# A change to a kernel

A Trainium2 kernel in raw Bass. Each change is traced through the code before it is run; then its result is given, and at the end why.

## The inputs

From the reference program:

~~~python
D_MODEL = 1024
BATCH = 1
SEQ = 128
DEPTH = 2
DEC_BATCH = 1
DEC_SEQ = 128
PAST_LEN = 128
GRID_W = 64
N_MIXERS = 2
N_CONV_LAYERS = (DEPTH + 1) // 2
N_ATTN_LAYERS = DEPTH // 2
CONV_WIDTH = 31
CONV_PAD = CONV_WIDTH // 2
N_HEADS = 16
N_KV_HEADS = 4
HEAD_DIM = 64
GQA_GROUP = N_HEADS // N_KV_HEADS
ATTN_WIDTH = N_HEADS * HEAD_DIM
WINDOW = 128
BAND_BLOCK = WINDOW
ROPE_THETA = 10000.0
ROPE_PAIRS = HEAD_DIM // 4
N_EXPERTS = 64
N_EXPERT_GROUPS = 8
TOPK_GROUPS = 4
TOP_K = 8
D_EXPERT = 256
D_SHARED = 256
ROUTED_SCALE = 2.5
MOE_BLOCK = 128
NORM_EPS = 1e-6
N_ADA = 6
kernel_name = 'hybrid_conv_swa_moe_diffusion_step'
_drawn_inputs = setup_inputs
def setup_inputs(seed: int = 0) -> dict:
    key = jax.random.key(seed)
    ks = jax.random.split(key, 32)
    f32 = jnp.float32
    D = D_MODEL
    nrm = lambda k, shape, s: jax.random.normal(k, shape, f32) * s
    return {
        'x_prompt': nrm(ks[0], (BATCH, SEQ, D), 1.0),
        'x_sample': nrm(ks[1], (DEC_BATCH, DEC_SEQ, D), 1.0),
        'cache_k': nrm(ks[2], (DEC_BATCH, N_ATTN_LAYERS, PAST_LEN, N_KV_HEADS, HEAD_DIM), 1.0),
        'cache_v': nrm(ks[3], (DEC_BATCH, N_ATTN_LAYERS, PAST_LEN, N_KV_HEADS, HEAD_DIM), 1.0),
        'c': nrm(ks[4], (DEC_BATCH, D), 1.0),
        'c_ctx': nrm(ks[5], (D,), 1.0),
        'ada_w': nrm(ks[6], (DEPTH, D, N_ADA * D), 0.5 * D ** -0.5),
        'ada_b': nrm(ks[7], (DEPTH, N_ADA * D), 0.02),
        'norm_mix': 1.0 + nrm(ks[8], (DEPTH, D), 0.01),
        'norm_ffn': 1.0 + nrm(ks[9], (DEPTH, D), 0.01),
        'conv_w1': nrm(ks[10], (N_CONV_LAYERS, D, 2 * D), D ** -0.5),
        'conv_b1': nrm(ks[11], (N_CONV_LAYERS, 2 * D), 0.02),
        'conv_dw': nrm(ks[12], (N_CONV_LAYERS, CONV_WIDTH, D), CONV_WIDTH ** -0.5),
        'conv_dw_b': nrm(ks[13], (N_CONV_LAYERS, D), 0.02),
        'conv_norm': 1.0 + nrm(ks[14], (N_CONV_LAYERS, D), 0.01),
        'conv_w2': nrm(ks[15], (N_CONV_LAYERS, D, D), D ** -0.5),
        'conv_b2': nrm(ks[16], (N_CONV_LAYERS, D), 0.02),
        'attn_wqkv': nrm(ks[17], (N_ATTN_LAYERS, D, ATTN_WIDTH + 2 * N_KV_HEADS * HEAD_DIM), D ** -0.5),
        'attn_q_norm': 1.0 + nrm(ks[18], (N_ATTN_LAYERS, HEAD_DIM), 0.01),
        'attn_k_norm': 1.0 + nrm(ks[19], (N_ATTN_LAYERS, HEAD_DIM), 0.01),
        'attn_sink': nrm(ks[20], (N_ATTN_LAYERS, N_HEADS), 0.5),
        'attn_wo': nrm(ks[21], (N_ATTN_LAYERS, ATTN_WIDTH, D), ATTN_WIDTH ** -0.5),
        'router_w': nrm(ks[22], (DEPTH, D, N_EXPERTS), D ** -0.5),
        'router_bias': nrm(ks[23], (DEPTH, N_EXPERTS), 0.01),
        'exp_w_gate': nrm(ks[24], (DEPTH, N_EXPERTS, D, D_EXPERT), D ** -0.5),
        'exp_w_up': nrm(ks[25], (DEPTH, N_EXPERTS, D, D_EXPERT), D ** -0.5),
        'exp_w_down': nrm(ks[26], (DEPTH, N_EXPERTS, D_EXPERT, D), D_EXPERT ** -0.5),
        'sh_w_gate': nrm(ks[27], (DEPTH, D, D_SHARED), D ** -0.5),
        'sh_w_up': nrm(ks[28], (DEPTH, D, D_SHARED), D ** -0.5),
        'sh_w_down': nrm(ks[29], (DEPTH, D_SHARED, D), D_SHARED ** -0.5),
    }
def setup_inputs(seed=0):
    import zlib
    import numpy as np
    out = dict(_drawn_inputs(seed))
    spreads = {}
    factors = {'norm_mix': 3.822, 'attn_q_norm': 6.73, 'attn_k_norm': 5.151, 'attn_sink': 6.447}
    for name, (base, spread) in spreads.items():
        noise = np.random.default_rng([zlib.crc32(name.encode()), seed]).standard_normal(out[name].shape)
        drawn = base * np.exp(spread * noise) if base else spread * noise
        out[name] = __import__('jax').numpy.asarray(drawn.astype(out[name].dtype))
    for name, factor in factors.items():
        out[name] = (out[name] * factor).astype(out[name].dtype)
    return out
~~~

## The kernel

This version passes the check below. Parts that the changes do not touch are left out, as marked.

~~~python
from contextlib import ExitStack
import concourse.bass as bass
from concourse import mybir
F32 = mybir.dt.float32
F32R = mybir.dt.float32r
BF16 = mybir.dt.bfloat16
I32 = mybir.dt.int32
ALU = mybir.AluOpType
ACT = mybir.ActivationFunctionType
AX_X = mybir.AxisListType.X
P = 128
D = 1024
KC = D // P
T = 128
G = 2
TT = G * T
L = 2
NADA = 6
TAPS = 31
PAD = TAPS // 2
NH, NKV, HD = 16, 4, 64
QG = NH // NKV
QKVW = (NH + 2 * NKV) * HD
NE, NGRP, TOPG, TOPK = 64, 8, 4, 8
EPG = NE // NGRP
DE = 256
FC = DE // P
ROUTED_SCALE = 2.5
EPS = 1e-6
SLOTS = 64
PAIRS = NE // 2
SPAN = 40
HALF = SLOTS // 2
AWAY, FAR = 1024.0, 16384.0
OVF_PAIRS = (3 * TT * TOPK // (SPAN + 2 * HALF + 1) + 3) // 4 * 2
MAXOVF = 2 * OVF_PAIRS
BIG = 1e30
EW = 3 * D * DE // P
N_DEEP = (PAIRS - 5) // 3
N_LOOP6 = (PAIRS - 8) // 6
TRIOS = (PAIRS + 1) // 3
STEPS = ((0, 2), (2, 5), (5, 8))
PLACES = (tuple((k, 8 + k, 16 + k) for k in range(8)),
          ((2, 4, 6), (1, 3, 5), (8, 11, 14), (0, 12, 24), (7, 10, 13), (16, 19, 22), (17, 20, 23), (9, 15, 21)))
N_PLACES = 25
TURN = P + 4
UNIT = 2 * D
N_UNITS = L * 3 * KC
EARLY = 4 * KC
def unit_slot(u):
    if u < KC:
        return u if u < 6 else u + 9
    if u < 3 * KC:
        return (u - KC) % 6
    if u < EARLY:
        return 6 + u - 3 * KC
    v = u - EARLY
    if v < 9:
        return 6 + v if v < 6 else 8 + v
    return v - 3 if v < 15 else 14
def unit_before(u):
    return next((v for v in range(u - 1, -1, -1) if unit_slot(v) == unit_slot(u)), None)
def unit_loads(u):
    return sum(unit_slot(v) == unit_slot(u) for v in range(u + 1))
POOL_CHUNKS, DVE_CHUNKS = (1, 4, 6), (0, 2, 3, 5, 7)
SUM_ORDER = (0, 1, 2, 3, 4, 5, 7, 6)
GATES_WITHIN = {0: (20, 1), 3: (4, 4), 5: (12, 6)}
W1_PART = (0, 0, 1, 1, 2, 2, 2, 2)
V_DW, V_B1, V_DWB, V_CN, V_B2, V_MIX, V_FFN, V_ADA = 0, 248, 264, 272, 280, 288, 304, 320
V_W = V_ADA + L * NADA * KC
C_ID, C_ONE, C_U, C_IOTA, C_TRI, C_COS, C_SIN = 0, 128, 256, 384, 448, 512, 576
C_W = 640
def build_kernel(nc, x_prompt, x_sample, cache_k, cache_v, c, c_ctx, ada_w, ada_b, norm_mix, norm_ffn,
                 conv_w1, conv_b1, conv_dw, conv_dw_b, conv_norm, conv_w2, conv_b2,
                 attn_wqkv, attn_q_norm, attn_k_norm, attn_sink, attn_wo,
                 router_w, router_bias, exp_w_gate, exp_w_up, exp_w_down,
                 sh_w_gate, sh_w_up, sh_w_down, consts, y_prompt, y_sample, new_k, new_v):
    with ExitStack() as ctx:
        def sb(name, shape, dt=F32):
            return ctx.enter_context(nc.sbuf_tensor(name, shape, dt))
        def sem(name):
            return ctx.enter_context(nc.semaphore(name))
        cst = sb("cst", [P, C_W])
        ident = cst[:, C_ID:C_ID + P]
        ones = cst[:, C_ONE:C_ONE + P]
        iota = cst[:, C_IOTA:C_IOTA + SLOTS]
        tri = cst[:, C_TRI:C_TRI + 64]
        cosT = cst[:, C_COS:C_COS + 32]
        sinT = cst[:, C_SIN:C_SIN + 32]
        ubf = sb("ubf", [P, 2, P], BF16)
        yT_at = nc.sbuf_base
        yT = sb("yT", [P, KC, TT])
        hT_at = nc.sbuf_base
        hT = sb("hT", [P, KC, TT])
        hb_at = nc.sbuf_base
        hb = sb("hb", [P, 3072])
        rstd_at = nc.sbuf_base
        rstd = sb("rstd", [P, TT])
        epsc = sb("epsc", [P, 1])
        spare = sb("spare", [P, 2])
# ... lines 101 to 130 left out
        S = sb("S", [P, 12288])
        W_at = nc.sbuf_base
        W = sb("W", [P, 4880])
        def rounded(name, shape, at, word):
            return nc.alloc_sbuf_tensor_at(name, shape, F32R, offset=at + 4 * word)
# ... lines 136 to 152 left out
        def ada_unit(u):
            slot = unit_slot(u)
            if slot < 6:
                return ada[:, slot, :]
            return ada_late[:, slot - 6, :] if slot < 14 else ada_last[:, slot - 14, :]
# ... lines 158 to 161 left out
        def gate_of(w):
            return w[:, 0:2048].rearrange("p (k f) -> p k f", k=KC)
        def up_of(w):
            return w[:, 2048:4096].rearrange("p (k f) -> p k f", k=KC)
        def gate_up_of(w):
            return w[:, 0:4096].rearrange("p (h k f) -> p k h f", h=2, k=KC)
        def down_of(w):
            return w[:, 4096:6144].rearrange("p (j n) -> p j n", j=FC)
        xg = nc.alloc_sbuf_tensor_at("xg", [P, N_PLACES, 2 * SLOTS], F32,
                                     offset=hT_at - 4 * (N_PLACES * 2 * SLOTS - KC * TT))[:, :, :]
        y_kept = nc.dram_tensor("y_kept", [L, P, KC * TT], F32).ap()
        y_back = hb[:, 0:KC * TT].rearrange("p (k t) -> p k t", k=KC)
        shh = W[:, 2688:3712].rearrange("p (j t) -> p j t", j=4)
        hid = vec[:, 0:DE]
# ... lines 176 to 190 left out
        arows = W[:, 3712:3840]
        hb_f = hb[:, :]
        sq = hb_f[:, 0:2048].rearrange("p (k t) -> p k t", k=KC)
        sgt = hb_f[:, 2048:2560].rearrange("p (b t) -> p b t", b=2)
        tmp2 = sgt
        odd = hb_f[:, 2560:2816]
        addend = [[sq[:, k, :] for k in range(KC)]] * 2 + [
            [W[:, k * G * (T + 2 * PAD):k * G * (T + 2 * PAD) + TT] for k in range(5)] + [W[:, 4608:4608 + TT]]]
        def product(c, j):
            if j == 0:
                return dwo[:, POOL_CHUNKS[c], :]
            if j == 1:
                return rstd[:, :] if c == 1 else hb_f[:, 2816:3072]
            return addend[c][(j - 2) % len(addend[c])]
        def additions(c, j):
            return (TAPS - 1) * c + j - 1
        arow = hT[:, 0:6, :].rearrange("p k t -> p (k t)").rearrange("p (b n) -> p b n", b=3)
        arow_late = W[:, 3840:4352]
        def ada_row(e):
            if e == 0:
                return hb_f[:, 2048:2560]
            return arow[:, e, :] if e < 3 else arow_late
        xtok = ring_f[:, 16384:16384 + 2048].rearrange("p (g n) -> p g n", g=G)
        ytok = ring_f[:, 0:2048].rearrange("p (g n) -> p g n", g=G)
        B0 = 2 * EW
        qkv = ring_f[:, B0:B0 + 3072].rearrange("p (g n) -> p g n", g=G)
        otok = ring_f[:, B0 + 3072:B0 + 5120].rearrange("p (g n) -> p g n", g=G)
        vctx = ring_f[:, B0 + 5120:B0 + 5376]
        kctx = ring_f[:, B0 + 5376:B0 + 5632]
        stat = ring_f[:, B0 + 5632:B0 + 5888]
        sq_sum = hb_f[:, 2048:2304]
        asq = hb_f[:, 512:3072].rearrange("p (g n) -> p g n", g=G)
        prob = hb_f[:, 512:2560].rearrange("p (b h s) -> p b h s", b=2, h=QG)
        oT = hT
        HEADS = [(1, j) for j in range(NKV)] + [(0, j) for j in range(NKV)]
        qTt = W[:, 0:2048].rearrange("p (c t) -> p c t", c=KC)
        kTt = W[:, 2048:2816].rearrange("p (c t) -> p c t", c=2)
        probT = W[:, 2816:3840].rearrange("p (b n) -> p b n", b=2)
        def half_of(part, h):
            return ypart[:, part, 512 - 512 * h:1024 - 512 * h]
        def by_row(bank):
            return bank[:, :].rearrange("p (m k) -> p k m", k=KC)
        ps = [ctx.enter_context(nc.psum_tensor(f"ps{i}", [P, 512], F32)) for i in range(8)]
        PG, PT, PGU, PY = ps[0], ps[1], ps[2], ps[3]
        CB = ps[3:7]
        AB = [ps[4], ps[5], ps[6], ps[3]]
        acc = ps[4:8]
        SHARED = [ps[4][:, 0:TT], ps[4][:, TT:2 * TT], ps[5][:, 0:TT], ps[6][:, 0:TT]]
        dve_step, act_step = sem("dve_step"), sem("act_step")
        ld_const, ld_x, ld_cond = sem("ld_const"), sem("ld_x"), sem("ld_cond")
        ld_rows, ld_small = sem("ld_rows"), sem("ld_small")
        rows_tr, rows_in = sem("rows_tr"), sem("rows_in")
        ld_ada = [sem(f"ld_ada{i}") for i in range(17)]
        ld_w1 = [sem(f"ld_w1_{i}") for i in range(3)]
        ld_w2, ld_kv, ld_wo = sem("ld_w2"), sem("ld_kv"), sem("ld_wo")
# ... lines 246 to 250 left out
        x_tr, x_in = sem("x_tr"), sem("x_in")
        sq_ready, sq_added, ss_ready, root_ready = sem("sq_ready"), sem("sq_added"), sem("ss_ready"), sem("root_ready")
        nr_ready, h_ready = sem("nr_ready"), [sem("h_ready_prompt"), sem("h_ready_latent")]
        cv_u, cv_gate, cv_in, cv_out = sem("cv_u"), sem("cv_gate"), sem("cv_in"), sem("cv_out")
        cv_product, cv_added = sem("cv_product"), sem("cv_added")
        cn_scaled, cn_ready = sem("cn_scaled"), sem("cn_ready")
        pj_out, pj_bias, pj_done = sem("pj_out"), sem("pj_bias"), sem("pj_done")
# ... lines 258 to 290 left out
        N_SMALL = 2 * L + 3
        block = ctx.enter_context(nc.Block())
        @block.sync
        def _(sp):
            sp.dma_start(cst[:, :], consts).then_inc(ld_const, 16)
            def load_ada(units):
                for u in units:
                    l, b, k = u // (3 * KC), u // KC % 3, u % KC
                    if unit_before(u) is not None:
                        sp.wait_ge(ada_used, unit_before(u) + 1)
                    rows = ada_w[l].rearrange("(p k) n -> k p n", k=KC)
                    sp.dma_start(ada_unit(u), rows[k, :, b * UNIT:(b + 1) * UNIT]
                                 ).then_inc(ld_ada[unit_slot(u)], 16)
            def load_weights(l, e, w, part, loaded):
                if part == "gu":
                    sp.dma_start(w[:, 0:2048], exp_w_gate[l, e].rearrange("(p k) f -> p (k f)", k=KC)
                                 ).then_inc(loaded, 16)
                    sp.dma_start(w[:, 2048:4096], exp_w_up[l, e].rearrange("(p k) f -> p (k f)", k=KC)
                                 ).then_inc(loaded, 16)
                else:
                    sp.dma_start(w[:, 4096:6144], exp_w_down[l, e].rearrange("(p j) n -> p (j n)", j=FC)
                                 ).then_inc(loaded, 16)
            def load_expert(l, e, s, part):
                load_weights(l, e, ring[:, s, :], part, ld_gu[l][s] if part == "gu" else ld_dn[l][s])
            def load_extra(l, b):
                for part, loaded in (("gu", ld_gu_x), ("dn", ld_dn_x)):
                    load_weights(l, 4 + b, extra[b], part, loaded[l][b])
            def expert_of(src, l, e):
                return src[l, e:e + 1] if type(e) is int else src[l, bass.ds(e, 1)]
# ... lines 320 to 332 left out
            def keep_y(l):
                sp.wait_ge(pj_done, KC * (l + 1))
                sp.dma_start(y_kept[l], yT[:, :, :].rearrange("p k t -> p (k t)")).then_inc(y_moved, 16)
            def load_shared(l):
                sp.dma_start(gate_of(shw), sh_w_gate[l].rearrange("(k p) f -> p k f", p=P)).then_inc(ld_sh, 16)
                sp.dma_start(up_of(shw), sh_w_up[l].rearrange("(k p) f -> p k f", p=P)).then_inc(ld_sh, 16)
                sp.dma_start(down_of(shw), sh_w_down[l].rearrange("(j p) n -> p j n", p=P)).then_inc(ld_sh, 16)
            sp.dma_start(xtok[:, 0, :], x_prompt[0]).then_inc(ld_x, 16)
            sp.dma_start(xtok[:, 1, :], x_sample[0]).then_inc(ld_x, 16)
            def load_w1(part, first, last):
                for h in range(2):
                    sp.dma_start(w1[:, :, h * D + first * P:h * D + last * P],
                                 conv_w1[0].rearrange("(k p) n -> p k n", p=P)[:, :, h * D + first * P:h * D + last * P]
                                 ).then_inc(ld_w1[part], 16)
# ... lines 347 to 351 left out
            def load_small(dst, src):
                sp.dma_start(dst, src).then_inc(ld_small, 16)
# ... lines 354 to 359 left out
            for l in range(L):
# ... lines 361 to 406 left out
                def load_pair(i, half, gu_before, dn_before, load):
                    sp.wait_ge(pe_gu[l], gu_before)
                    for b in range(2):
                        load(l, 2 * i + b, 2 * half + b, "gu")
                    sp.wait_ge(pe_dn[l], dn_before)
                    for b in range(2):
                        load(l, 2 * i + b, 2 * half + b, "dn")
# ... lines 414 to 420 left out
                def overflow_pair(it, half):
                    e = [sp.value_load(table[0:1, bass.ds(4 * it + 2 * half + b + 1, 1)],
                                       min_val=0, max_val=NE - 1) for b in range(2)]
                    sp.wait_ge(pe_gu[l], 2 * it + half + PAIRS - 1)
                    for b in range(2):
                        load_expert_at(l, e[b], 2 * (1 + half) + b, "gu")
                    sp.wait_ge(pe_dn[l], 4 * it + 2 * half + 2 * PAIRS - 2)
                    for b in range(2):
                        load_expert_at(l, e[b], 2 * (1 + half) + b, "dn")
# ... lines 430 to 439 left out
                sp.wait_ge(y_moved, 32 * l + 16)
                sp.dma_start(hb[:, 0:KC * TT], y_kept[l]).then_inc(y_moved, 16)
                if l == 0:
                    sp.wait_ge(pe_dn[0], 2 * PAIRS - 8)
# ... lines 444 to 446 left out
                    for n, (first, last) in enumerate(((0, 512), (512, QKVW))):
                        sp.dma_start(wqkv[:, :, first:last],
                                     attn_wqkv[0, :, first:last].rearrange("(k p) n -> p k n", p=P)
                                     ).then_inc(ld_qkv[n], 16)
                    load_ada(range(EARLY + 8, EARLY + 9))
            for h in range(2):
                for g, y in enumerate((y_prompt, y_sample)):
                    if 2 * h + g < 3:
                        sp.wait_ge(y_out, 2 * h + g + 1)
# ... lines 456 to 460 left out
        def _(pe):
            def ada_products(units, bank):
                for u in units:
                    k, slot = u % KC, unit_slot(u)
                    pe.wait_ge(ld_ada[slot], 16 * unit_loads(u))
                    for j in range(4):
                        mm = pe.matmul(bank[32 * j:32 * j + 32, :], scT[:, k, :], ada_unit(u)[:, j * 512:(j + 1) * 512],
                                       start=(k == 0), stop=(k == KC - 1))
                    mm.then_inc(ada_used, 1)
            def ada_transposes(e, bank):
                pe.wait_ge(ada_rows, e + 1)
                for q in range(4):
                    mm = pe.transpose(bank[:, q * P:(q + 1) * P], ada_row(e)[:, q * P:(q + 1) * P], ident)
                mm.then_inc(ada_cols, 1)
            def sum_squares(n, bank, first=0, last=KC):
                for i in range(first, last):
                    k = SUM_ORDER[i] if n == 2 else i
                    pe.wait_ge(sq_ready, KC * (n - 1) + i + 1)
                    mm = pe.matmul(ps[bank][:, 0:TT], ones, sq[:, k, :], start=(i == 0), stop=(i == KC - 1))
                if last == KC:
                    mm.then_inc(ss_ready, 1)
            def project(w, x, ready, per, loaded, banks):
                pe.wait_ge(loaded, 16)
                for b in range(4):
                    for h in range(2):
                        for k in range(KC):
                            if b == h == 0:
                                pe.wait_ge(ready, k // per + 1)
                            mm = pe.matmul(banks[b][:, h * TT:(h + 1) * TT],
                                           w[:, k, (2 * b + h) * P:(2 * b + h + 1) * P],
                                           x[:, k, :], start=(k == 0), stop=(k == KC - 1))
                    mm.then_inc(pj_out, 1)
            pe.wait_ge(ld_const, 16)
            pe.wait_ge(ld_x, 32)
            for b in range(4):
                for h in range(2):
                    for g in range(G):
                        mm = pe.transpose(ps[3 + b][:, (2 * h + g) * T:(2 * h + g + 1) * T],
                                          xtok[:, g, (2 * b + h) * P:(2 * b + h + 1) * P], ident)
                mm.then_inc(x_tr, 1)
            pe.wait_ge(cond_ready, 1)
            ada_products(range(2), ps[0])
            sum_squares(1, 7)
            ada_products(range(2, KC - 1), ps[0])
            pe.wait_ge(ld_rows, 128)
            for cc in range(KC):
                pe.transpose(ps[1][:, cc * TAPS:(cc + 1) * TAPS], dwrow[0:TAPS, cc * P:(cc + 1) * P],
                             ident[0:TAPS, 0:TAPS])
            pe.transpose(ps[1][:, V_B1:V_ADA], crow[0:9 * KC, :], ident[0:9 * KC, 0:9 * KC])
            pe.transpose(ps[1][:, V_ADA:V_W], arows[0:L * NADA * KC, :], ident[0:L * NADA * KC, 0:L * NADA * KC]
                         ).then_inc(rows_tr, 1)
            ada_products(range(KC - 1, KC), ps[0])
            ada_transposes(0, ps[0])
            for l in range(L):
                if l == 1:
                    ada_products(range(EARLY, EARLY + 6), ps[2])
                    pe.wait_ge(sq_added, KC - 1)
                    pe.matmul(ps[0][:, 0:TT], ones, sq_sum, start=True, stop=True).then_inc(ss_ready, 1)
                    ada_products(range(EARLY + 6, EARLY + 8), ps[2])
                if l == 0:
                    def conv_input(n):
                        if n >= 4:
                            pe.wait_ge(cv_in, n - 3)
                        pe.wait_ge(ld_w1[W1_PART[n]], 32)
                        for h in range(2):
                            for k in range(KC):
                                if n == h == 0:
                                    for g in range(G):
                                        pe.wait_ge(h_ready[g], k + 1)
                                mm = pe.matmul(ps[3 + n % 4][:, h * TT:(h + 1) * TT],
                                               w1[:, k, h * D + n * P:h * D + (n + 1) * P],
                                               hT[:, k, :], start=(k == 0), stop=(k == KC - 1))
                        mm.then_inc(cv_u, 1)
                    conv_input(0)
                    pe.wait_ge(rows_in, 1)
                    for n in range(1, KC):
                        conv_input(n)
                        if 4 <= n < 7:
                            ada_products(range(KC + 2 * n - 8, KC + 2 * n - 6), ps[1])
                    ada_products(range(2 * KC - 2, 2 * KC), ps[1])
                    ada_products(range(2 * KC, 2 * KC + 4), ps[2])
                    sum_squares(2, 7, 0, 6)
                    ada_transposes(1, ps[1])
                    sum_squares(2, 7, 6, KC)
                    ada_products(range(2 * KC + 4, 3 * KC), ps[2])
                    project(w2, dwo, cn_ready, 1, ld_w2, CB)
                    ada_transposes(2, ps[2])
                    ada_products(range(3 * KC, 3 * KC + 4), ps[0])
                else:
                    def qkv_product(g, n):
                        for k in range(KC):
                            if n == 0:
                                pe.wait_ge(h_ready[g], 2 * KC + k + 1)
                            if g == 1 and n < 2 and k == 0:
                                pe.wait_ge(ld_qkv[n], 16)
                            mm = pe.matmul(ps[3 * g + n][:, :], hT[:, k, g * T:(g + 1) * T],
                                           wqkv[:, k, n * 512:(n + 1) * 512], start=(k == 0), stop=(k == KC - 1))
                        mm.then_inc(at_qkv, 1)
                    def qk_transposes(g, banks):
                        pe.wait_ge(at_nrm, 2 - g)
                        for b, bank in enumerate(banks):
                            for q in range(4 if b < 2 else 2):
                                mm = pe.transpose(bank[:, q * P:(q + 1) * P],
                                                  qkv[:, g, b * 512 + q * P:b * 512 + (q + 1) * P], ident)
                            mm.then_inc(at_tr, 1)
# ... lines 566 to 577 left out
                    def at_scores(m):
# ... lines 579 to 587 left out
                        for q in range(QG):
                            for b in range(2):
                                j = HEADS[2 * m + b][1]
                                mm = pe.matmul(ps[2 * b + q // 2][:, (q % 2) * 256:(q % 2) * 256 + keys],
                                               qTt[HD * b:HD * b + HD, (j // 2) * QG + q, g * T:(g + 1) * T],
                                               kTt[HD * b:HD * b + HD, j // 2, k0:k0 + keys], start=True, stop=True)
                        mm.then_inc(at_s, 1)
                    def at_transposes(i):
                        nk = 1 + HEADS[i][0]
                        pe.wait_ge(at_exp, i + 1)
                        if i == 2:
                            pe.wait_ge(at_trc, 7)
                        for kk in range(nk):
                            for q in range(QG):
                                mm = pe.transpose(ps[4 + kk][:, q * T:(q + 1) * T],
                                                  prob[:, i % 2, q, kk * T:(kk + 1) * T], ident)
                        mm.then_inc(at_pt, 1)
# ... lines 605 to 620 left out
                    at_scores(0)
                    ada_products(range(EARLY + 9, EARLY + 12), ps[7])
                    for i in range(G * NKV):
                        at_transposes(i)
                        if i % 2 == 0 and i + 2 < G * NKV:
                            at_scores(i // 2 + 1)
                        if i % 2 == 1:
                            ada_products([EARLY + 12 + i // 2], ps[7])
                        at_values(i)
                        if i == 1:
                            pe.wait_ge(at_on, 2)
                            qk_transposes(0, [ps[4], ps[5], ps[6]])
                    pe.wait_ge(at_on, G * NKV)
                    for b in range(4):
                        for h in range(2):
                            for g in range(G):
                                mm = pe.transpose(
                                    ps[b][:, (2 * h + g) * T:(2 * h + g + 1) * T],
                                    otok[:, g, (2 * b + h) * P:(2 * b + h + 1) * P], ident)
                        mm.then_inc(at_ot, 1)
                    ada_transposes(5, ps[7])
                    project(wo, oT, at_otc, 2, ld_wo, AB)
                if l == 1:
                    pe.wait_ge(mod_ready, 6)
                sum_squares(3 if l == 0 else 5, 7)
                if l == 0:
                    ada_products(range(3 * KC + 4, EARLY), ps[0])
                pe.wait_ge(root_ready, 3 if l == 0 else 5)
                for k in range(KC):
                    for g in range(G):
                        pe.wait_ge(h_ready[g], (2 * l + 1) * KC + k + 1)
                        mm = pe.matmul(ps[7][64 * g:64 * g + 64, 0:T], rw[:, l, k, :], hT[:, k, g * T:(g + 1) * T],
                                       start=(k == 0), stop=(k == KC - 1))
                mm.then_inc(rt_logits, 1)
                if l == 0:
                    pe.wait_ge(ada_rows, 4)
                for g in range(G):
                    for h in range(2):
                        for k in range(4):
                            mm = pe.transpose(ps[2 * g + h][:, k * P:(k + 1) * P],
                                              hT[:, 4 * h + k, g * T:(g + 1) * T], ident)
                        mm.then_inc(ht_tr, 1)
                        if g == h == 0:
                            pe.wait_ge(rt_rows, l + 1)
                            pe.transpose(ps[7][:, 2 * P:2 * P + 2 * NE], logits, ident).then_inc(rt_turned, 1)
                pe.wait_ge(ld_sh, 48 * (l + 1))
                def shared_hidden(i):
                    w = gate_of(shw) if i < 2 else up_of(shw)
                    for k in range(KC):
                        mm = pe.matmul(SHARED[i], w[:, k, (i % 2) * P:(i % 2 + 1) * P],
                                       hT[:, k, :], start=(k == 0), stop=(k == KC - 1))
                    return mm
# ... lines 673 to 676 left out
                pe.wait_ge(rt_sel, l + 1)
                pe.matmul(ps[7][:, 0:NE], ubf[:, 0, :], selb[:, 0, :], start=True, stop=True)
                pe.matmul(ps[7][:, NE:2 * NE], ubf[:, 0, :], selb[:, 1, :], start=True, stop=True)
                pe.matmul(ps[7][:, 2 * NE:3 * NE], ubf[:, 1, :], selb[:, 0, :], start=True, stop=True)
                for g in range(G):
                    mm = pe.matmul(ps[7][0:NE, 3 * NE + 2 * g:3 * NE + 2 * g + 2], selb[:, g, :], ubf[:, 1, 0:2],
                                   start=True, stop=True)
                mm.then_inc(rt_rank, 1)
                shared_hidden(2).then_inc(sh_up, 1)
                pe.wait_ge(rt_nov, l + 1)
                pe.matmul(ps[7][:, 0:NE], novb[:, :], ubf[0:NE, 0, 0:NE], start=True, stop=True)
                pe.matmul(ps[7][0:NE, NE:NE + 2], ubf[0:NE, 0, 0:NE], novb[:, 0:2], start=True, stop=True)
                mm = pe.matmul(ps[7][0:1, 2 * NE:2 * NE + 2], ubf[0:NE, 1, 0:1], novb[:, 0:2], start=True, stop=True)
                mm.then_inc(rt_pos, 1)
                if l == 0:
# ... lines 692 to 694 left out
                pe.matmul(ps[7][0:1, 0:MAXOVF], ubf[0:NE, 1, 0:1], ovl[:, :],
                          start=True, stop=True).then_inc(rt_tab, 1)
                def shared_down():
                    pe.wait_ge(rt_table, l + 1)
                    for j in range(FC):
                        for n, k in enumerate((6, 7, 0, 1, 2, 3, 4, 5)):
                            if n == 0 or j == 0 and k == 4:
                                pe.wait_ge(sh_hid, 2 * l + 1 + (n != 0 or j != 0))
                            mm = pe.matmul(acc[k // 2][:, (k % 2) * TT:(k % 2 + 1) * TT],
                                           down_of(shw)[:, j, k * P:(k + 1) * P],
                                           shh[:, 2 + j, :], start=(k % 2 == 0 and j == 0), stop=False,
                                           skip_group_check=True)
                    mm.then_inc(sh_done, 1)
                def spanned(v, g):
                    at = 0 if g == 0 else SLOTS - SPAN
                    return v.rearrange("p (e s) -> p e s", s=SLOTS)[:, :, at:at + SPAN]
                def gather(buffer, k, bank):
                    for n, (g, part) in enumerate((g, part) for g in range(G) for part in range(2)):
                        held = h_hi[:, g, k, :] if part == 0 else h_lo[g][:, k, :]
                        mm = pe.matmul(spanned(bank[:, 0:6 * SLOTS], g), held, spanned(hot[buffer][:, g, :], g),
                                       start=(n == 0), stop=(n == 2 * 2 - 1), skip_group_check=True)
                    mm.then_inc(pe_gather[l], 1)
                def gather_next(t, buffer, k, bank):
                    if k == 0:
                        pe.wait_ge(dve_g[l], t + 2)
                    pe.wait_ge(act_xg[l], KC * (t + 1) + (k if bank is PG else k - 1))
                    gather(buffer, k, bank)
                def weights_of(half):
                    if half == 2:
                        return extra, ld_gu_x[l], ld_dn_x[l]
                    return ([ring[:, 2 * half + b, :] for b in range(2)], ld_gu[l][2 * half:2 * half + 2],
                            ld_dn[l][2 * half:2 * half + 2])
# ... lines 727 to 740 left out
                def combine_t(i, buffer, m):
                    pe.wait_ge(dve_w[l], i + 1)
                    for g in range(G):
                        o = 512 - TT - 4 + P * g
                        mm = pe.matmul(PT[:, o:o + TURN], hot[buffer][:, g, 2 * SLOTS * m:2 * SLOTS * (m + 1)],
                                       turn[g], start=(g == 0), stop=(g == G - 1), skip_group_check=True)
                    mm.then_inc(pe_ct[l], 1)
                def hidden_t(i):
                    pe.wait_ge(dve_h[l], i + 1)
                    pe.wait_ge(dve_c[l], i + 1)
                    for j in range(FC):
                        mm = pe.transpose(PT[:, j * P:(j + 1) * P],
                                          hid.rearrange("p (m j) -> p j m", j=FC)[:, j, :], ident)
                    mm.then_inc(pe_ht[l], 1)
# ... lines 755 to 768 left out
                def combine(i, par):
                    for n, k in enumerate((4, 5, 6, 7, 0, 1, 2, 3)):
                        if n % 4 == 0:
                            pe.wait_ge(dve_ylo[l], 2 * i + 1 + n // 4)
                        for part in range(2):
                            pe.matmul(acc[k // 2][:, (k % 2) * TT:(k % 2 + 1) * TT], ypart[:, part, k * P:(k + 1) * P],
                                      comb[:, par, :], start=False, stop=False, skip_group_check=True)
# ... lines 776 to 828 left out
                with pe.If(nov > 2):
                    overflow_pair(0, 1)
                    with pe.If(nov > 4):
                        with pe.Fori(1, OVF_PAIRS // 2) as it:
                            for par in range(2):
                                with pe.If(nov > 4 * it + 2 * par):
                                    overflow_pair(it, par)
                pe.matmul(PG[:, 0:2], ones, ones[:, 0:2], start=True, stop=True).then_inc(moe_done, 1)
            for h in range(2):
                for k in range(4 * h, 4 * h + 4):
# ... lines 839 to 845 left out
        def _(act):
            steps = [0]
            def step(ins):
                steps[0] += 1
                ins.then_inc(act_step, 1)
                act.wait_ge(act_step, steps[0])
            def cols(v):
                return v.rearrange("(p k) -> p k", k=KC)
            def rows(v):
                return v.rearrange("(c p) -> c p", p=P)
# ... lines 856 to 872 left out
            def ada_copy(e, bank):
                act.wait_ge(ada_used, KC * (e + 1))
                act.activation(ada_row(e), bank[:, :], ACT.Copy).then_inc(ada_rows, 1)
            def load_table(function):
                act.activation(spare[:, 1:2], spare[:, 0:1], function)
            def squares(src, n, ready, value, bank=7):
                load_table(ACT.Sqrt)
                for k in range(KC):
                    act.wait_ge(ready, value(k))
                    act.activation(sq[:, k, :], src[:, k, :], ACT.Square).then_inc(sq_ready, 1)
                act.wait_ge(ss_ready, n)
                act.activation(rstd[:, :], ps[bank][:, 0:TT], ACT.Sqrt, bias=epsc[:, 0:1], scale=1.0 / D
                               ).then_inc(root_ready, 1)
            def affine(l, which):
                act.wait_ge(mod_ready, 3 * l + (1 if which == 0 else 3))
                for k in range(KC):
                    act.wait_ge(nr_ready, (2 * l + which) * KC + k + 1)
                    v = hT[:, k, 0:T]
                    act.activation(v, v, ACT.Identity, scale=modA[:, l, which, 0, k:k + 1],
                                   bias=mod[:, l, 0, 3 * which * KC + k:3 * which * KC + k + 1]
                                   ).then_inc(h_ready[0], 1)
            for l in range(L):
# ... lines 895 to 901 left out
                if l == 0:
                    def products(c, first, last):
                        n = POOL_CHUNKS[c]
                        act.wait_ge(cv_in, n + 1)
                        for j in range(first, last):
# ... lines 907 to 923 left out
                            ins.then_inc(cv_product, 1)
                    def conv_squares(first, last):
                        for k in SUM_ORDER[first:last]:
                            if k in POOL_CHUNKS:
                                act.wait_ge(cv_added, (TAPS - 1) * (POOL_CHUNKS.index(k) + 1))
                            else:
                                act.wait_ge(cv_out, DVE_CHUNKS.index(k) + 1)
                            act.activation(sq[:, k, :], dwo[:, k, :], ACT.Square).then_inc(sq_ready, 1)
                    for n in range(KC):
                        act.wait_ge(cv_u, n + 1)
# ... lines 934 to 959 left out
                    conv_squares(6, KC)
                    act.wait_ge(ss_ready, 2)
                    act.activation(rstd[:, :], ps[7][:, 0:TT], ACT.Sqrt, bias=epsc[:, 0:1], scale=1.0 / D
                                   ).then_inc(root_ready, 1)
# ... lines 964 to 975 left out
                else:
                    def qkv_copies(g, products):
                        for n in products:
                            act.wait_ge(at_qkv, 3 * (1 - g) + n + 1)
                            dst, src = qkv[:, g, n * 512:(n + 1) * 512], ps[3 * g + n][:, :]
                            if n < 2:
                                dst = dst.rearrange("p (q o d) -> p q o d", o=2, q=QG)
                                src = src.rearrange("p (o q d) -> p q o d", o=2, q=QG)
                            act.activation(dst, src, ACT.Copy).then_inc(at_part, 1)
                    def qk_roots(n, first, last):
                        act.wait_ge(at_qk, n)
                        act.activation(stat[:, first:last], stat[:, first:last], ACT.Sqrt,
                                       bias=epsc[:, 0:1], scale=1.0 / HD).then_inc(at_root, 1)
                    def qk_copies(g, banks):
                        for b, bank in enumerate(banks):
                            act.wait_ge(at_tr, 3 * (1 - g) + b + 2)
                            if b < 2:
                                act.activation(qTt[:, 4 * b:4 * b + 4, g * T:(g + 1) * T],
                                               bank[:, :].rearrange("p (c t) -> p c t", c=4), ACT.Copy
                                               ).then_inc(at_trc, 1)
                            else:
                                act.activation(kTt[:, :, g * T:(g + 1) * T],
                                               bank[:, 0:256].rearrange("p (c t) -> p c t", c=2), ACT.Copy
                                               ).then_inc(at_trc, 1)
# ... lines 1000 to 1051 left out
                def gathered(n, places, k, bank, pairs=3):
                    act.wait_ge(pe_gather[l], n + 1)
                    first, second, third = places[k]
                    blocks = xg[:, first:first + (pairs - 1) * (second - first) + 1:second - first, :]
                    act.activation(blocks, bank[:, 0:2 * SLOTS * pairs].rearrange("p (m s) -> p m s", m=pairs), ACT.Copy
                                   ).then_inc(act_xg[l], 1)
                def silu(i):
                    act.wait_ge(pe_gu[l], i + 1)
                    act.activation(silu_h, PGU[:, 0:DE], ACT.Silu).then_inc(act_silu[l], 1)
                def y_parts(i):
                    for h, bank in enumerate((PGU, PY)):
                        act.wait_ge(pe_dn[l], 2 * i + 1 + h)
                        act.activation(half_of(0, h), bank[:, :], ACT.Copy).then_inc(act_yhi[l], 1)
                def pair(i, c, t):
                    silu(i)
                    steps = range(*STEPS[c % 3]) if c < 3 * (TRIOS - 1) else ()
                    for k in steps:
                        gathered(KC * (t + 1) + k, PLACES[(c // 3 + 1) % 2], k, PY if k == steps[-1] else PG)
                    y_parts(i)
# ... lines 1071 to 1082 left out
                def overflow_pair(it, par):
                    i = 2 * it + par + PAIRS
                    for k in range(KC):
                        gathered(KC * (TRIOS + 2 * it + par - 1) + k, PLACES[0], k, PG, pairs=1)
                    silu(i)
                    y_parts(i)
                with act.If(nov > 2):
                    overflow_pair(0, 1)
                    with act.If(nov > 4):
                        with act.Fori(1, OVF_PAIRS // 2) as it:
                            for par in range(2):
                                with act.If(nov > 4 * it + 2 * par):
                                    overflow_pair(it, par)
            for h in range(2):
                for g in range(G if h == 0 else 1):
                    act.wait_ge(y_tr, 2 * h + g + 1)
                    act.activation(ytok[:, g, 512 * h:512 * h + 512], ps[2 * g + h][:, :], ACT.Copy
                                   ).then_inc(y_out, 1)
        @block.gpsimd
        def _(pool):
            for c in range(len(POOL_CHUNKS)):
                for j in range(2, TAPS):
                    pool.wait_ge(cv_product, TAPS * c + j + 1)
                    if j >= 4:
                        pool.wait_ge(cv_added, additions(c, j - 2))
                    o = product(c, j % 2)
                    pool.tensor_tensor(o, o, product(c, j), ALU.add).then_inc(cv_added, 1)
                pool.wait_ge(cv_added, additions(c, TAPS - 1))
                pool.tensor_tensor(product(c, 0), product(c, 0), product(c, 1), ALU.add).then_inc(cv_added, 1)
            for k in range(1, KC):
                pool.wait_ge(sq_ready, 3 * KC + k + 1)
                if k > 1:
                    pool.wait_ge(sq_added, k - 1)
                pool.tensor_tensor(sq_sum, sq[:, 0, :] if k == 1 else sq_sum, sq[:, k, :], ALU.add).then_inc(sq_added, 1)
        @block.vector
        def _(dve):
            steps = [0]
            def step(ins):
                steps[0] += 1
                ins.then_inc(dve_step, 1)
                dve.wait_ge(dve_step, steps[0])
            dve.memset(spare[:, 0:1], 1.0)
            dve.memset(epsc[:, :], EPS)
            dve.memset(scT[:, :, 2:32], 0.0).then_inc(cond_zero, 1)
            dve.wait_ge(ld_const, 16)
            dve.tensor_copy(ubf[:, 0, :], cst[:, C_U:C_U + P])
            dve.tensor_copy(ubf[:, 1, :], ones)
            dve.memset(upad[:, :, :, 0:PAD], 0.0)
            dve.memset(upad[:, :, :, PAD + T:], 0.0)
            def ada_finish(e, bank):
                l, b = divmod(e, 3)
                dve.wait_ge(ada_cols, e + 1)
                for cd in range(2):
                    src = bank[:, :].rearrange("p (q j r) -> p j q r", q=4, j=4)[:, :, :, cd]
                    ins = dve.tensor_tensor(
                        mod[:, l, cd, 16 * b:16 * b + 16].rearrange("p (j q) -> p j q", j=4), src,
                        adab[:, l, 2 * b:2 * b + 2, :].rearrange("p s (j q) -> p (s j) q", j=2), ALU.add)
                if b != 1:
# ... lines 1141 to 1147 left out
            def affine(l, which, k):
                dve.wait_ge(nr_ready, (2 * l + which) * KC + k + 1)
                v = hT[:, k, T:2 * T]
                dve.tensor_scalar(v, v, modA[:, l, which, 1, k:k + 1],
                                  mod[:, l, 1, 3 * which * KC + k:3 * which * KC + k + 1],
                                  ALU.mult, ALU.add).then_inc(h_ready[1], 1)
# ... lines 1154 to 1174 left out
            for l in range(L):
                normalise(l, 0)
                if l == 0:
                    def gated(n):
                        dve.wait_ge(cv_gate, n + 1)
                        dve.scalar_tensor_tensor(
                            upad[:, n, :, PAD:PAD + T], ps[3 + n % 4][:, 0:TT].rearrange("p (g t) -> p g t", g=G),
                            cch[:, 0, n:n + 1], sgt[:, n % 2, :].rearrange("p (g t) -> p g t", g=G),
                            ALU.add, ALU.mult).then_inc(cv_in, 1)
                    def convolve(cc):
                        outs = [ps[0][:, o * TT:(o + 1) * TT].rearrange("p (g t) -> p g t", g=G) for o in range(2)]
                        for j in range(TAPS):
                            o, x, tap = outs[j % 2], upad[:, cc, :, j:j + T], dwc[:, cc, j:j + 1]
# ... lines 1188 to 1285 left out
                    def prob_copies(i):
                        dve.wait_ge(at_pt, i + 1)
                        for kk in range(1 + HEADS[i][0]):
                            ins = dve.tensor_copy(probT[:, kk, :], ps[4 + kk][:, :])
                        ins.then_inc(at_ptc, 1)
                    def outputs(i):
                        g, j = HEADS[i]
                        step(dve.tensor_tensor(stat[:, 72 + 4 * i:76 + 4 * i], stat[:, 72 + 4 * i:76 + 4 * i],
                                               stat[:, 112 + 4 * i:116 + 4 * i], ALU.add))
                        step(dve.reciprocal(stat[:, 72 + 4 * i:76 + 4 * i], stat[:, 72 + 4 * i:76 + 4 * i]))
                        dve.wait_ge(at_o, i + 1)
                        dve.tensor_tensor(
                            otok[:, g, 4 * j * HD:4 * (j + 1) * HD].rearrange("p (h d) -> p h d", h=QG),
                            ps[6][:, 0:QG * HD].rearrange("p (h d) -> p h d", h=QG),
                            stat[:, 72 + 4 * i:76 + 4 * i, None].to_broadcast([P, QG, HD]), ALU.mult
                        ).then_inc(at_on, 1)
# ... lines 1302 to 1388 left out
                step(dve.tensor_reduce(novc[:, 4:5], novc[:, 8:12], AX_X, ALU.add))
                dve.tensor_scalar(novb[:, :], ones[0:NE, :], novc[:, 4:5], None, ALU.mult).then_inc(rt_nov, 1)
                for i in range(4):
                    g, h = divmod(i, 2)
# ... lines 1393 to 1397 left out
                def shared_half(j):
                    dve.wait_ge(sh_silu, l + 1)
                    dve.wait_ge(sh_up, 2 * l + j + 1)
                    dve.tensor_tensor(shh[:, 2 + j, :], shh[:, j, :], SHARED[2 + j], ALU.mult).then_inc(sh_hid, 1)
# ... lines 1402 to 1411 left out
                def column(values, e):
                    return values[:, e:e + 1] if type(e) is int else values[:, bass.ds(e, 1)]
                def one_hots(t, buffer):
                    for n in range(6):
                        for g in range(G):
                            ins = dve.tensor_scalar(hot[buffer][:, g, SLOTS * n:SLOTS * (n + 1)], iota,
                                                    column(rank[:, g, :], 6 * t + n), None, ALU.is_equal)
                    ins.then_inc(dve_g[l], 1)
                def slot_weights(i):
                    src = wt2[:, :, :, 2 * i:2 * i + 2] if type(i) is int else wt2[:, :, :, bass.ds(2 * i, 2)]
                    dve.tensor_copy(wst, src).then_inc(dve_w[l], 1)
                def combine_copy(i, par):
                    dve.wait_ge(pe_ct[l], i + 1)
                    for g in range(G):
                        o = 512 - TT - 4 + TURN * g
                        dve.tensor_copy(comb[:, par, g * T:(g + 1) * T], PT[:, o:o + T])
                    for b in range(2):
                        ins = dve.tensor_reduce(
                            wslot[64 * b:64 * b + 64, par:par + 1],
                            PT[64 * b:64 * b + 64, 384 - 4:384].rearrange("p (s b) -> p b s", b=2)[:, b, :], AX_X, ALU.add)
                    ins.then_inc(dve_c[l], 1)
                def hidden(i, par):
                    dve.wait_ge(act_silu[l], i + 1)
                    dve.wait_ge(dve_c[l], i + 1)
                    dve.scalar_tensor_tensor(hid, silu_h, wslot[:, par:par + 1], PGU[:, DE:2 * DE],
                                             ALU.mult, ALU.mult).then_inc(dve_h[l], 1)
                def hidden_copy(i):
                    dve.wait_ge(pe_ht[l], i + 1)
                    dve.tensor_copy(hidT.rearrange("p j s -> p (j s)"), PT[:, 0:256]).then_inc(dve_ht[l], 1)
                def y_rest(i):
                    for h, bank in enumerate((PGU, PY)):
                        dve.wait_ge(act_yhi[l], 2 * i + 1 + h)
                        dve.tensor_tensor(half_of(1, h), bank[:, :], half_of(0, h), ALU.subtract
                                          ).then_inc(dve_ylo[l], 1)
# ... lines 1446 to 1466 left out
                def overflow_experts(j):
                    return [dve.value_load(table[0:1, bass.ds(2 * j + b + 1, 1)], min_val=0, max_val=NE - 1)
                            for b in range(2)]
# ... lines 1470 to 1485 left out
                def overflow_weights(j):
                    for b, e in enumerate(overflow_experts(j)):
                        ins = dve.tensor_copy(wst[:, :, :, b:b + 1], wt2[:, :, :, bass.ds(e, 1)])
                    ins.then_inc(dve_w[l], 1)
                def pair(i, c, t):
                    if c == PAIRS - 1:
                        overflow_weights(0)
                    elif c < PAIRS - 1:
                        slot_weights(i + 1)
                    if c % 3 == 2 and c < 3 * (TRIOS - 2):
                        one_hots(t + 2, c // 3 % 2)
                    hidden(i, c % 2)
                    hidden_copy(i)
                    if c < PAIRS:
                        combine_copy(i + 1, 1 - c % 2)
                    y_rest(i)
# ... lines 1502 to 1516 left out
                def overflow_pair(it, par):
                    i = 2 * it + par + PAIRS
                    overflow_weights(2 * it + par)
                    overflow_hot(2 * it + par)
                    combine_copy(i, par)
                    hidden(i, par)
                    hidden_copy(i)
                    y_rest(i)
# ... lines 1525 to 1557 left out
_INS = ['x_prompt', 'x_sample', 'cache_k', 'cache_v', 'c', 'c_ctx', 'ada_w', 'ada_b', 'norm_mix', 'norm_ffn',
# ... lines 1559 to 1561 left out
_OUTS = [(1, T, D), (1, T, D), (1, 1, T, NKV, HD), (1, 1, T, NKV, HD)]
def kernel(**inputs):
# ... lines 1564 to 1569 left out
    for name in _INS:
        a = _np.ascontiguousarray(inputs[name])
        arrays[f"in_{name}_dram"] = a
        args.append(nc.dram_tensor(f"in_{name}_dram", a.shape, _mybir.dt.from_np(a.dtype), kind="ExternalInput").ap())
    a = shape_constants()
    arrays["in_consts_dram"] = a
    args.append(nc.dram_tensor("in_consts_dram", a.shape, F32, kind="ExternalInput").ap())
    for i, shape in enumerate(_OUTS):
        args.append(nc.dram_tensor(f"out_{i}_dram", shape, F32, kind="ExternalOutput").ap())
# ... lines 1579 to 1582 left out
~~~

## The check

Each version is built for the chip and then run in the instruction-level simulator with its race detector on. The run must end, and the outputs must be finite and agree with the reference within bounds. A version can fail by a data race, a semaphore race, a deadlock, NaN or inf, wrong values, a read of memory that it has not written, or a refusal by the build. The simulator fills memory that was never written with NaN and refuses most reads of bytes that still belong to an earlier tile.

## Change 1, to the kernel above

~~~diff
--- before.py
+++ after.py
@@ -65,6 +65,8 @@
 POOL_CHUNKS, DVE_CHUNKS = (1, 4, 6), (0, 2, 3, 5, 7)
 SUM_ORDER = (0, 1, 2, 3, 4, 5, 7, 6)
 GATES_WITHIN = {0: (20, 1), 3: (4, 4), 5: (12, 6)}
+SQ_POOL = 6
+SQ_ADDED = (SQ_POOL - 1, SQ_POOL + KC - 2, 2 * SQ_POOL + KC - 3)
 W1_PART = (0, 0, 1, 1, 2, 2, 2, 2)
 V_DW, V_B1, V_DWB, V_CN, V_B2, V_MIX, V_FFN, V_ADA = 0, 248, 264, 272, 280, 288, 304, 320
 V_W = V_ADA + L * NADA * KC
@@ -218,7 +220,7 @@
         vctx = ring_f[:, B0 + 5120:B0 + 5376]
         kctx = ring_f[:, B0 + 5376:B0 + 5632]
         stat = ring_f[:, B0 + 5632:B0 + 5888]
-        sq_sum = hb_f[:, 2048:2304]
+        sq_sum = hb_f[:, 2560:2816]
         asq = hb_f[:, 512:3072].rearrange("p (g n) -> p g n", g=G)
         prob = hb_f[:, 512:2560].rearrange("p (b h s) -> p b h s", b=2, h=QG)
         oT = hT
@@ -514,7 +516,7 @@
             for l in range(L):
                 if l == 1:
                     ada_products(range(EARLY, EARLY + 6), ps[2])
-                    pe.wait_ge(sq_added, KC - 1)
+                    pe.wait_ge(sq_added, SQ_ADDED[1])
                     pe.matmul(ps[0][:, 0:TT], ones, sq_sum, start=True, stop=True).then_inc(ss_ready, 1)
                     ada_products(range(EARLY + 6, EARLY + 8), ps[2])
                 if l == 0:
@@ -642,7 +644,12 @@
                     project(wo, oT, at_otc, 2, ld_wo, AB)
                 if l == 1:
                     pe.wait_ge(mod_ready, 6)
-                sum_squares(3 if l == 0 else 5, 7)
+                pe.wait_ge(sq_added, SQ_ADDED[2 * l])
+                pe.matmul(ps[7][:, 0:TT], ones, sq_sum, start=True, stop=False)
+                for k in range(SQ_POOL, KC):
+                    pe.wait_ge(sq_ready, KC * (2 + 2 * l) + k + 1)
+                    mm = pe.matmul(ps[7][:, 0:TT], ones, sq[:, k, :], start=False, stop=(k == KC - 1))
+                mm.then_inc(ss_ready, 1)
                 if l == 0:
                     ada_products(range(3 * KC + 4, EARLY), ps[0])
                 pe.wait_ge(root_ready, 3 if l == 0 else 5)
@@ -1109,11 +1116,13 @@
                     pool.tensor_tensor(o, o, product(c, j), ALU.add).then_inc(cv_added, 1)
                 pool.wait_ge(cv_added, additions(c, TAPS - 1))
                 pool.tensor_tensor(product(c, 0), product(c, 0), product(c, 1), ALU.add).then_inc(cv_added, 1)
-            for k in range(1, KC):
-                pool.wait_ge(sq_ready, 3 * KC + k + 1)
-                if k > 1:
-                    pool.wait_ge(sq_added, k - 1)
-                pool.tensor_tensor(sq_sum, sq[:, 0, :] if k == 1 else sq_sum, sq[:, k, :], ALU.add).then_inc(sq_added, 1)
+            for n, last in enumerate((SQ_POOL, KC, SQ_POOL)):
+                for k in range(1, last):
+                    pool.wait_ge(sq_ready, (n + 2) * KC + k + 1)
+                    if k > 1:
+                        pool.wait_ge(sq_added, SQ_ADDED[n] - last + k)
+                    pool.tensor_tensor(sq_sum, sq[:, 0, :] if k == 1 else sq_sum, sq[:, k, :], ALU.add
+                                       ).then_inc(sq_added, 1)
         @block.vector
         def _(dve):
             steps = [0]
~~~

### Trace

**Step 1, the hunks.**
- Constants: `SQ_POOL = 6`; `SQ_ADDED = (5, 6+8-2, 12+8-3) = (5, 12, 17)`.
- `sq_sum` moves from hb_f words 2048:2304 to 2560:2816. Shape [P, 256] F32 stays.
- PE, l == 1 mix norm: the wait on `sq_added` goes from 7 to 12.
- PE, both ffn norms: `sum_squares(3 or 5, 7)` becomes one matmul of `sq_sum` and two of `sq[:, 6]` and `sq[:, 7]` into ps[7][:, 0:256], with waits on `sq_added` and `sq_ready`, and one `ss_ready` increment.
- Pool: one summing loop becomes three, with `last` = 6, 8, 6.

**Step 2, the counts of `sq_ready`.** ACT increments it once per square: norm 1 gives 8, `conv_squares` brings 16, the ffn norm of l = 0 brings 24, the mix norm of l = 1 brings 32, and its ffn norm 40. The old waits agree: `KC * (n - 1) + i + 1` for n = 3 and 5 gives 17..24 and 33..40, and the old pool loop waited `3 * KC + k + 1`. New pool: `(n + 2) * KC + k + 1` gives 18 at n = 0, k = 1 (squares 0 and 1 present), 22 at k = 5; 26..32 for n = 1; 34..38 for n = 2. Each value names the square being read. PE: `KC * (2 + 2 * l) + k + 1` gives 23, 24 for l = 0 and 39, 40 for l = 1. These match squares 6 and 7.

**Step 3, the counts of `sq_added`.** Only the pool increments it.
- n = 0: five adds, 1..5. At k = 2 the wait is 5 - 6 + 2 = 1; at k = 5 it is 4. Last value 5 = SQ_ADDED[0].
- n = 1: seven adds, 6..12. At k = 2 the wait is 12 - 8 + 2 = 6, the first add of this round; at k = 7 it is 11. Last 12.
- n = 2: five adds, 13..17. At k = 2: 17 - 6 + 2 = 13; at k = 5: 16. Last 17.

PE waits 5 at l = 0 (`SQ_ADDED[0]`), 12 at the mix norm of l = 1, 17 at its ffn norm (`SQ_ADDED[2]`). Every add is followed by a completion wait before the next read of `sq_sum`, so the in-place chain holds even under the Trainium skill's GPSIMD page, which says consecutive Pool instructions do not order one another between cores. All threshold values are met by one engine's increments in a fixed chain, so no wait can be met by a foreign increment.

**Step 4, does the pool overwrite `sq_sum` while PE still reads it?** The k = 1 add has no `sq_added` wait. Round n = 1 writes first after `sq_ready` ≥ 26. ACT makes that square after its previous `squares` call, which holds `act.wait_ge(ss_ready, n)` with n = 3. That third increment is on the final matmul of the new group, issued after the `sq_sum` matmul; the TensorE page says matmuls start and complete in program order. So the read is over. Round n = 2 waits 34, made after ACT passed `ss_ready` 4, which is attached to `pe.matmul(ps[0][:, 0:TT], ones, sq_sum, ...)` itself. Both reuses are ordered.

**Step 5, are the squares themselves overwritten early?** PE no longer reads squares 0..5 in the ffn norms; the pool does. The next writer of `sq` must wait for the pool. PE waits 5 (or 17) before the group, so `ss_ready` 3 or 5 implies the pool's last add. ACT and whatever follows `root_ready` come behind that. The removed PE waits on squares 0..5 are covered by the pool's waits. Closed.

**Step 6, who else owns words 2560:2816 of hb?** Views printed:
- `odd = hb_f[:, 2560:2816]`: the name suits the odd-tap sum of the depthwise convolution; its body is left out. The DVE finishes the convolution before the last `cv_out`; then come `conv_squares`, the norm, `project(w2, ...)`, the residual, and only then square 16. Round n = 0 starts after square 18, so a convolution use of `odd` is past.
- `product(c, 1)` for c = 0, 2 is 2816:3072, adjacent and disjoint.
- `sgt`/`tmp2` and `ada_row(0)` are 2048:2560, now disjoint; the old place lay under `tmp2`, which could be live during the projection.
- `asq` is 512:3072, covering both the old and new place. The mix-norm read of `sq_sum` precedes `ss_ready` 4, the root, the normalised rows, the qkv products, and so the first qk squares. For round n = 2, `asq` was finished before q and k were transposed (`at_nrm`), long before `project(wo, ...)` and the squares that release the pool.
- `prob` ends at 2560; `y_back` ends at 2048.

Whether an omitted line uses `odd` in the projection's residual work cannot be read here. The MoE views in the omitted lines may also use hb; their users end before yT is final and the l = 1 squares begin, and the MoE of l = 0 starts only after the h rows that follow `ss_ready` 3. No printed line conflicts.

**Step 7, PSUM bank 7.** The group opens with `start=True` on ps[7][:, 0:TT], then `start=False` twice on the same columns: one group, bits cleared once. Was the bank's former content still being read? At l = 0 the former reader is ACT's root from `ss_ready` 2, earlier in ACT's queue than squares 17 and up. `sq_added` 5 requires square 22, whose write comes after ACT's earlier read; the increments happen on completion and ACT is FIFO. At l = 1, `ada_transposes(5, ps[7])` wrote the bank and the DVE reads it in `ada_finish`; `pe.wait_ge(mod_ready, 6)` still stands before the matmul. Between the group's matmuls only waits occur. The reader waits `ss_ready` 3 or 5. No collision arises.

**Step 8, could it hang?** At l = 0 PE waits for the pool, the pool for ACT squares, ACT for the projected residual, and that for `project(w2)` already issued by PE. At l = 1 the same holds with `project(wo)`. The pool's queue enters round 0 after the convolution adds, which ACT's `conv_squares` needed anyway. Nothing in the chain waits on PE work placed behind the new waits: `ada_products(range(3 * KC + 4, EARLY))` follows, but the ffn squares need only row groups already transposed.

**Step 9, operands and values.** Pool reads and writes SBUF F32 only; PE operands are F32 in SBUF, 128 rows by 256 columns, as before. The `ones` product of the pool's sum plus squares 6 and 7 is the full sum over eight chunks, differing only by fp32 rounding. `sq_sum` is fully written at k = 1 before any read, so no stale word enters. The names `SQ_POOL` and `SQ_ADDED` are module level, with `KC` defined above them.

**Step 10, weighing.** The counts, reuse order, bank guards and sums close. The riskiest access is the pool's write to words 2560:2816 in round 0, beside DVE temporaries; it is held behind `pool.wait_ge(sq_ready, (n + 2) * KC + k + 1)`, and the residual doubt lies in omitted uses of `odd`. The forecast is a pass.

Verdict before the run: it passes the check (chance of passing: 88 in 100).

### Result

The version passed the check. It also gave the right result on a Trainium2 chip.

## Why change 1 passed

A near version failed with a data race:

~~~text
RaceCondition: Single-core race (core 0)
WRITE(hb) without proper synchronization with prior op READ(hb) which is DVE instruction #221, but this WRITE is only synchronized with DVE instructions through #220.
Prior Instruction I-7447 : DVE TensorScalarPtr wait:S[pj_bias]>=7 out=[dt.float32@yT_set+1536:[[2048, 128], [1, 128]]] in=[dt.float32@hb_set+2048:[[3072, 128], [1, 128]], dt.float32@mod_set+22:[[192, 128], [1, 1]], dt.float32@yT_set+1536:[[2048, 128], [1, 128]]] op0=AluOpType.mult reverse0=False op1=AluOpType.add reverse1=False apply_transpose=False is_tensor_scalar_addr=False is_scalar_tensor_tensor=True is_tensor_tensor_scan=False negate_second_output=False 
[cut]
~~~

From that version to this one:

~~~diff
--- before.py
+++ after.py
@@ -221,5 +221,5 @@
         kctx = ring_f[:, B0 + 5376:B0 + 5632]
         stat = ring_f[:, B0 + 5632:B0 + 5888]
-        sq_sum = hb_f[:, 2048:2304]
+        sq_sum = hb_f[:, 2560:2816]
         asq = hb_f[:, 512:3072].rearrange("p (g n) -> p g n", g=G)
         prob = hb_f[:, 512:2560].rearrange("p (b h s) -> p b h s", b=2, h=QG)
~~~

The risk is where the pool's running sum lives. Before the change it was formed only for the mix norm of l = 1. Now it also runs in both ffn norms, directly behind a projection, and its first add waits only for two squares: `pool.wait_ge(sq_ready, (n + 2) * KC + k + 1)`, 18 at n = 0, k = 1. Those squares guarantee the residual update of early chunks, not of all eight.

At 2048:2304 the sum lies under `tmp2 = sgt`, words 2048:2560. The near version's message names the DVE read `hb_set+2048` into `yT_set+1536`, chunk 6, after `pj_bias` ≥ 7. The racing write is cut. It is likely the pool's first add into `sq_sum`, the one with the wait of 18.

`sq_sum = hb_f[:, 2560:2816]` leaves `tmp2`. Another printed name there, `odd`, serves the earlier convolution (its body is left out). In the passing kernel the old place was safe because no projection ran beside the l = 1 mix norm.

The rule, from the code and the message: a write needs a wait that covers every earlier read of its bytes by another engine. The l = 1 ffn round of the near version is not run to a message.

The trace in hindsight. The forecast was right. Step 6 decided it: it saw that the old place lay under `tmp2`, "which could be live during the projection", which is the pair's reader in the near run.

One slip in step 6: "only then square 16". By step 2's count `conv_squares` already brings 16, so the first residual square is number 17; the argument is unaffected. The recounted waits 18, 22, 26, 34 and 5, 12, 17 agree with the code.

Step 6 rested on left-out lines for the use of `odd` and for MoE views of hb, and step 7 for part of `ada_finish`. The pass settles these for the simulator's detector; the chip run shows only a right result.

To carry over. When a summing loop on another engine is extended to further norms, check at each new use which views of the scratch words are still being read, and whether the first write's wait covers all chunks of that reader or only the early ones.
